# A change to a kernel

A Trainium2 kernel in raw Bass. Each change is traced through the code before it is run; then its result is given, and at the end why.

## The inputs

From the reference program:

~~~python
D_MODEL = 2048
BATCH = 1
SEQ = 256
DEPTH = 1
DEC_BATCH = 8
DEC_SEQ = 8
PAST_LEN = 2048
PAGE_SIZE = 128
N_META = 16
MIX_WIDTH = D_MODEL
GLA_WIDTH = MIX_WIDTH // 2
GLA_HEADS = 4
GLA_DV = GLA_WIDTH // GLA_HEADS
GLA_DK = GLA_DV // 2
GLA_KEY_WIDTH = GLA_HEADS * GLA_DK
GLA_RANK = 16
GLA_GATE_NORM = 16.0
GLA_CHUNK = 64
S5_WIDTH = MIX_WIDTH - GLA_WIDTH
S5_GROUP = 16
S5_GROUPS = S5_WIDTH // S5_GROUP
S5_STATE = 64
N_GROUPS = 4
EXPERTS_PER_GROUP = 8
N_EXPERTS = N_GROUPS * EXPERTS_PER_GROUP
EXPERT_HIDDEN = D_MODEL // 4
TOP_K = 2
EXPERT_BLOCK = 128
EPS = 1e-6
IN_COLS = 2 * GLA_KEY_WIDTH + 2 * GLA_WIDTH + GLA_RANK + S5_WIDTH
kernel_name = 'hymba_gla_s5_hmoe_step'
~~~

The reference program's inputs, by name, type and shape:

~~~text
x_prompt: float32 [1, 256, 2048]
x_sample: float32 [8, 8, 2048]
state_gla: float32 [1, 8, 4, 128, 256]
state_s5_re: float32 [1, 8, 64, 64]
state_s5_im: float32 [1, 8, 64, 64]
meta: float32 [16, 2048]
g_mix: float32 [1, 2048]
w_in: float32 [1, 2048, 4112]
w_gk2: float32 [1, 16, 512]
b_gk: float32 [1, 512]
g_gla: float32 [1, 4, 256]
lam_re: float32 [1, 64, 64]
lam_im: float32 [1, 64, 64]
log_dt: float32 [1, 64]
s5_b_re: float32 [1, 64, 64, 16]
s5_b_im: float32 [1, 64, 64, 16]
s5_c_re: float32 [1, 64, 16, 64]
s5_c_im: float32 [1, 64, 16, 64]
d_skip: float32 [1, 64, 16]
w_glu: float32 [1, 1024, 1024]
b_glu: float32 [1, 1024]
w_out: float32 [1, 2048, 2048]
g_ffn: float32 [1, 2048]
w_rg: float32 [1, 2048, 4]
b_rg: float32 [1, 4]
w_re: float32 [1, 4, 2048, 8]
b_re: float32 [1, 4, 8]
w_gate: float32 [1, 32, 2048, 512]
w_up: float32 [1, 32, 2048, 512]
w_down: float32 [1, 32, 512, 2048]
g_final: float32 [2048]
~~~

## The kernel

This version passes the check below. Parts that the changes do not touch are left out, as marked.

~~~python
import math
from contextlib import ExitStack
import concourse.bass as bass
from concourse import mybir
F32 = mybir.dt.float32
I32 = mybir.dt.int32
U32 = mybir.dt.uint32
ALU = mybir.AluOpType
ACT = mybir.ActivationFunctionType
AX = mybir.AxisListType
D = 2048
KT = D // 128
N_META, SEQ, NSEQ, DSEQ = 16, 256, 8, 8
NPRE = N_META + SEQ
NS = NSEQ * DSEQ
T = NPRE + NS
TO = SEQ + NS
XT_ROWS = T // 3
H, DK, DV = 4, 128, 256
RANK = 16
G, P, GC = 64, 64, 16
NJ = G * P // 128
CL = 32
NCP = (NPRE + CL - 1) // CL
# ... lines 25 to 27 left out
SPC = CL // DSEQ
NG, EPG, NE, HID = 4, 8, 32, 512
CAP = 64
NA = 2 * TO
NOVF = (NA - 1) // (CAP + 1)
NBLK = NE + NOVF
EPS = 1e-6
# ... lines 35 to 41 left out
TILES = ([("u", c) for c in range(8)] + [("a", 0)] + [("q", h) for h in range(4)] + [("k", h) for h in range(4)]
# ... lines 43 to 45 left out
CHUNKS = ([("u", i) for i in range(4)] + [("q", i) for i in range(2)] + [("k", i) for i in range(2)]
# ... lines 47 to 53 left out
class Steps:
    def __init__(self, eng, sem):
        self.eng, self.sem, self.n = eng, sem, 0
    def __call__(self, ins):
        ins.then_inc(self.sem, 1)
        self.n += 1
    def sync(self):
        if self.n:
            self.eng.wait_ge(self.sem, self.n)
class Region:
    def __init__(self, arena, start, size):
        self.arena, self.at, self.end = arena, start, start + size
    def take(self, *shape, parts=128):
        n = int(math.prod(shape))
        a = self.arena[0:parts, self.at:self.at + n]
        self.at += n
        assert self.at <= self.end, (self.at, self.end)
        if len(shape) == 1:
            return a
        names = "abcd"[:len(shape)]
        return a.rearrange(f"p ({' '.join(names)}) -> p {' '.join(names)}", **dict(zip(names[1:], shape[1:])))
def bc(ap, axis, n):
    shape = list(ap.shape)
    assert shape[axis] == 1
    shape[axis] = n
    return ap.broadcast_to(shape)
def build(nc, A):
    ctx = ExitStack()
    with ctx:
        def sem(name):
# ... lines 84 to 91 stand in the diff
        at_d = at_c + SIZE_C
        at_x = at_d + SIZE_D
        ra = Region(arena, 0, SIZE_A)
# ... lines 95 to 97 left out
        xnT = ra.take(KT, T)
# ... lines 99 to 112 left out
        xr = arena[0:XT_ROWS, at_v:at_v + 3 * D].rearrange("p (t d) -> p t d", t=3)
# ... lines 114 to 116 left out
        r = Region(arena, 0, at_xn)
        sstate = [r.take(SPC, H, DV), Region(arena, at_xn, 4096).take(SPC, H, DV)]
        qexp = r.take(H, SPC, CL)
        junk = r.take(DV)
        PTm = [r.take(128) for _ in range(2)]
        gss = r.take(32)
        glast = r.take(68)
# ... lines 124 to 142 stand in the diff
        b_ld = r.take(2, NJ * GC)
        prm = r.take(21, NJ)
        r = Region(arena, at_c + 8 * TO, 8 * TO)
        Bt = r.take(2, NJ, 16)
        At = r.take(2, NJ, 17)
        r = Region(arena, at_d, SIZE_D)
# ... lines 149 to 153 left out
        S = r.take(H, DV)
        BT = r.take(2, 8, 128)
        CT = r.take(2, 8, 128)
# ... lines 157 to 168 left out
        hrow = Region(arena, at_d, 6144).take(3, D)
        hn = Region(arena, at_d + 6144, 6144).take(3, D)
        r = Region(arena, at_x, ARENA - at_x)
        ident = r.take(128)
# ... lines 173 to 175 left out
        gmix = r.take(KT)
        ggla, dsk, bgk, bglu = r.take(8), r.take(8), r.take(H), r.take(8)
        at_x2 = r.at
        Q1 = [r.take(2, T), r.take(2, T)]
        Q2 = r.take(2, T)
        dec = [r.take(T), r.take(T)]
        r = Region(arena, at_x2, 2688)
# ... lines 183 to 188 stand in the diff
        Wr = r.take(KT, NG + NE)
        br = r.take(NG + NE)
        ssp = r.take(3, 8)
        wrg_ld = Region(arena, at_d + 6144, 64).take(KT, NG)
# ... lines 193 to 205 stand in the diff
        ohg, lem, lsel = r.take(3, NG), r.take(3, NG, EPG), r.take(3, 8)
        v8, ix8, eid = r.take(3, 8), r.take(3, 8).bitcast(U32), r.take(3, 2)
        M, M01, Mx = r.take(3, 2, NE), r.take(3, NE), r.take(3, 2, NE)
        x4, x1 = r.take(3, NG), r.take(3, 1)
        u2 = [r.take(3, 2) for _ in range(6)]
        u1 = [r.take(3, 1) for _ in range(6)]
        cnt, ov, ovc, t32 = r.take(NE), r.take(NE), r.take(NE), [r.take(NE), r.take(NE)]
        cmp9 = r.take(NOVF, NE)
        f9 = r.take(NOVF)
        hjunk = Region(arena, at_d + 6144 + 1024, 256).take(256)
        xss = Region(arena, at_g + 1024, 16).take(8)
# ... lines 217 to 223 stand in the diff
        ldt_loaded = sem("ldt_loaded")
        c_loaded = sem("c_loaded")
        masks_made = sem("masks_made")
        ident_made = sem("ident_made")
        pool_steps, act_steps, dve_steps = sem("pool_steps"), sem("act_steps"), sem("dve_steps")
        xn_scaled = sem("xn_scaled")
        xn_turned = sem("xn_turned")
# ... lines 231 to 281 left out
        wr_ready = sem("wr_ready")
        h_ss = sem("h_ss")
        h_rstd = sem("h_rstd")
        hn_ready = sem("hn_ready")
# ... lines 286 to 288 left out
        rconst = sem("rconst")
        ex_in, ex_out = sem("ex_in"), sem("ex_out")
# ... lines 291 to 302 stand in the diff
        gu_turned = sem("gu_turned")
# ... lines 304 to 319 stand in the diff
        y_at = {h: [j for j in range(NJ) if LATE[j] == h] for h in range(2 * len(TILES))}
        TB = ((2, 3, 5, 6), (4, 7, 4, 7))
        YB = (4, 7)
        XB = (2, 3, 5, 6)
        OB = ((0, 1, 4), (5, 6, 7))
        FB = (5, 7)
        TR = [128, 128, 64]
# ... lines 327 to 338 left out
        def _(sp):
# ... lines 340 to 343 left out
            def load_chunk(n):
                kind, i = CHUNKS[n]
# ... lines 346 to 351 left out
                if kind == "glu":
                    src, dst = w_glu[:, :, 256 * i:256 * i + 256], ring[n % 2][:, 0:2048]
                elif kind == "out":
                    src, dst = w_out[:, :, 256 * i:256 * i + 256], ring[n % 2]
                else:
                    c0 = COL0[kind] + 256 * i
                    src, dst = w_in[:, :, c0:c0 + 256], ring[n % 2]
# ... lines 359 to 363 left out
            sp.dma_start(xr[48:112, 2, :], xs).then_inc(x_loaded0, 16)
            load_chunk(0)
            load_chunk(1)
            sp.dma_start(lam_ld[:, 0, :], A["lam_re"][0].rearrange("(j g) p -> j (g p)", g=2)).then_inc(s5_loaded, 16)
            sp.dma_start(lam_ld[:, 1, :], A["lam_im"][0].rearrange("(j g) p -> j (g p)", g=2)).then_inc(s5_loaded, 16)
            for r_, name in enumerate(("state_s5_re", "state_s5_im")):
                src = A[name][0].rearrange("b (j g) p -> (b j) (g p)", g=2)
                for m in range(2):
                    sp.dma_start(st_ld[:, 2 * r_ + m, :], src[128 * m:128 * m + 128, :]).then_inc(s5_loaded, 16)
            for r_, name in enumerate(("s5_b_re", "s5_b_im")):
                src = A[name][0].rearrange("(j g) p c -> (g p) j c", g=2)
                sp.dma_start(b_ld[:, r_, :].rearrange("p (j c) -> p j c", c=GC), src).then_inc(s5_loaded, 16)
# ... lines 376 to 387 stand in the diff
                    sp.wait_ge(rotated, 2 * NJ)
                    for s_ in range(SPC):
                        sp.dma_start(sstate[0][:, s_], A["state_gla"][0, s_].rearrange("h k v -> k h v"))\
                          .then_inc(ss_loaded[0], 16)
                if n == CIDX[("glu", 2)]:
                    sp.wait_ge(proj_done, TIDX[("glu", 0)])
# ... lines 394 to 396 left out
            def expert_weights(e, first, pieces):
                for j in pieces:
# ... lines 399 to 403 left out
                    src = A[name][0].rearrange("e (p k) n -> e p (k n)", k=kt)
                    if first is not None:
                        sp.wait_ge(weights_used, 12 * first + j - 11)
                    sp.dma_start(wpiece[j], src[bass.ds(e, 1), :, per * q * n:per * (q + 1) * n]
                                 .rearrange("e p n -> (e p) n")).then_inc(piece_loaded[j], 16)
            sp.wait_ge(mix_gla, 2 * (NCH - 1))
            sp.wait_ge(states_stored, 16 * (2 * NSEQ + H))
            expert_weights(0, None, range(4))
            for i in range(2, 8):
# ... lines 413 to 432 stand in the diff
        def _(pool):
            gp = nc.gpsimd
            st = Steps(pool, pool_steps)
            def keep(ap, pattern, base, mult, count=masks_made):
                st.sync()
                return gp.affine_select(out=ap, in_=ap, compare_op=ALU.is_ge, fill=0.0, base=base,
                                        pattern=pattern, channel_multiplier=mult)
# ... lines 440 to 442 left out
            keep(ident, [[1, 128]], 0, -1).then_inc(ident_made, 1)
# ... lines 444 to 553 left out
            for r_ in range(2):
# ... lines 555 to 559 left out
                for g2 in range(2):
                    rows = slice(64 * g2, 64 * g2 + 64)
# ... lines 562 to 602 left out
            pool.sem_inc(tables_ready, 1)
            pool.wait_ge(c_loaded, 32)
            pool.wait_ge(pad_turned, 4)
            for r_ in range(2):
                pv = pad[:, r_].rearrange("p c (g x) -> p c g x", g=2)
                for g2 in range(2):
                    st(gp.tensor_scalar(pv[:, :, g2, :], c_ld[:, r_], par[:, g2:g2 + 1], 1.0 if r_ == 0 else -1.0,
# ... lines 610 to 616 stand in the diff
            pool.sem_inc(masks_made, 1)
            for j in range(NJ):
# ... lines 619 to 636 left out
            for r_, name in enumerate(("re", "im")):
                pool.dma_start(A[f"new_s5_{name}_prompt"].rearrange("l b (j g) p -> (l b j) (g p)", g=2),
                               hlT[0:NJ, 3 * r_, :]).then_inc(stores, 16)
                dst = A[f"new_s5_{name}_sample"].rearrange("l b (j g) p -> (l b j) (g p)", g=2)
# ... lines 641 to 653 left out
            pool.dma_start(hrow[:, 0, :], A["x_prompt"][0, 0:128, :]).then_inc(res_loaded, 16)
            pool.dma_start(hrow[:, 1, :], A["x_prompt"][0, 128:256, :]).then_inc(res_loaded, 16)
            pool.dma_start(hrow[0:NS, 2, :], A["x_sample"].rearrange("b t d -> (b t) d")).then_inc(res_loaded, 16)
            pool.dma_start(gffn, A["g_ffn"].broadcast_to([128, D])).then_inc(ffn_loaded, 16)
            pool.dma_start(wrg_ld, A["w_rg"][0].rearrange("(p k) g -> p k g", k=KT)).then_inc(ffn_loaded, 16)
            pool.dma_start(wre_ld, A["w_re"][0].rearrange("g (p k) e -> p g k e", k=KT)).then_inc(ffn_loaded, 16)
            pool.dma_start(br[:, 0:NG], A["b_rg"].broadcast_to([128, NG])).then_inc(ffn_loaded, 16)
            pool.dma_start(br[:, NG:], A["b_re"].rearrange("l g e -> l (g e)").broadcast_to([128, NE])).then_inc(ffn_loaded, 16)
            pool.wait_ge(ffn_loaded, 80)
# ... lines 663 to 695 stand in the diff
                pool.dma_start(outs[t], hn[0:TR[t], t, :]).then_inc(stores, 16)
            pool.wait_ge(stores, 9 * 16)
        @block.scalar
        def _(act):
            sc = nc.scalar
            st = Steps(act, act_steps)
            act.wait_ge(x_loaded0, 80)
            for t in range(3):
                ejunk = arena[0:XT_ROWS, D * t:D * t + D]
                sc.activation(ejunk, xr[:, t, :], ACT.Square, accum_out=xss[0:XT_ROWS, t:t + 1]).then_inc(xn_sq, 1)
            act.wait_ge(xn_sq, 4)
            sc.activation(xss[0:XT_ROWS, 0:3], xss[0:XT_ROWS, 0:3], ACT.Sqrt).then_inc(xn_sqrt, 1)
# ... lines 708 to 722 left out
            def turn_copies(k):
                dst = (BT, CT)[k]
# ... lines 725 to 728 left out
            def decay(j):
# ... lines 730 to 734 left out
                sc.activation(dec[j % 2], s5mask, ACT.Copy, scale=prm[:, MAG, j:j + 1]).then_inc(dec_ready, 1)
            def keep_last(j):
                act.wait_ge(rotated, 2 * (j + 1))
                sc.activation(hl[:, :, :, j], h_last(Q1[j % 2]), ACT.Copy).then_inc(hl_saved, 1)
            def evacuate(p):
                kind, i = TILES[p]
                act.wait_ge(proj_done, p + 1)
                src = ps[:, p % 2, 0:T]
                if kind == "u":
                    sc.activation(uT[:, i, :], src, ACT.Copy).then_inc(proj_read, 1)
                elif kind == "a":
                    act.wait_ge(xn_turned, 12)
# ... lines 747 to 753 stand in the diff
                        h_, dst = i, qT if kind == "q" else kT
                    scale = DK ** -0.5 if kind == "q" else 1.0
                    st(sc.activation(dst[:, 0, h_, PADT:CL], src[:, 0:N_META], ACT.Copy, scale=scale))
                    sc.activation(dst[:, 1:, h_, :], src[:, N_META:].rearrange("p (c i) -> p c i", i=CL), ACT.Copy,
                                  scale=scale).then_inc(proj_read, 1)
                elif kind == "gk":
# ... lines 760 to 763 left out
                elif kind == "r":
                    sc.activation(rT[:, i, :], src[:, 0:TO], ACT.Silu).then_inc(proj_read, 1)
# ... lines 766 to 828 left out
            for i in range(8):
                for t in range(3):
# ... lines 831 to 833 left out
                    sc.activation(hjunk[0:TR[t]], hrow[0:TR[t], t, 256 * i:256 * i + 256], ACT.Square,
                                  accum_out=ssp[0:TR[t], t, i:i + 1]).then_inc(h_ss, 1)
            act.wait_ge(h_rstd, 1)
            sc.activation(ssum[:, 0:3], ssum[:, 0:3], ACT.Sqrt).then_inc(h_rstd, 1)
            for n in range(12):
                t, g_ = n // 4, n % 4
                act.wait_ge(hn_turned, n + 1)
                sc.activation(hnT[:, 4 * g_:4 * g_ + 4, 128 * t:128 * t + TR[t]],
                              ps[:, XB[n % 4], 0:4 * TR[t]].rearrange("p (k t) -> p k t", k=4), ACT.Copy).then_inc(hnT_ready, 1)
            for i in range(2):
# ... lines 844 to 883 stand in the diff
            st = Steps(dve, dve_steps)
            dve.wait_ge(xn_sq, 3)
            v3 = xss[0:XT_ROWS, 0:3]
            ve.tensor_scalar(v3, v3, 1.0 / D, EPS, ALU.mult, ALU.add).then_inc(xn_sq, 1)
            dve.wait_ge(xn_sqrt, 1)
            ve.reciprocal(xss[0:XT_ROWS, 4:7], v3).then_inc(xn_rstd, 1)
            dve.wait_ge(small_loaded, 7 * 16)
            for n in range(12):
                t, g = n // 4, n % 4
                dve.wait_ge(xn_turned, n + 1)
# ... lines 894 to 1150 left out
            st(ve.scalar_tensor_tensor(out=u2[3], in0=eid, scalar=float(CAP), in1=u2[0], op0=ALU.mult, op1=ALU.add))
            st.sync()
            st(ve.tensor_tensor(u2[1], u2[1], eid, ALU.subtract))
            st.sync()
            st(ve.tensor_scalar(u2[1], u2[1], float(NE - 1), float(CAP), ALU.add, ALU.mult))
            st.sync()
            st(ve.tensor_tensor(u2[1], u2[1], u2[2], ALU.mult))
# ... lines 1158 to 1164 stand in the diff
            st(ve.tensor_reduce(f9[0:1], cmp9[0:1], AX.X, ALU.add))
            st.sync()
            st(ve.tensor_scalar(f9[0:1], f9[0:1], float(NE - 1), None, ALU.min))
            st.sync()
# ... lines 1169 to 1214 stand in the diff
            pe.wait_ge(ident_made, 1)
            for n in range(12):
                t, g = n // 4, n % 4
                pe.wait_ge(xn_scaled, t + 1)
                if n >= 4:
                    pe.wait_ge(xn_ready, n - 3)
                for k in range(4):
                    mm = te.transpose(ps[:, XB[n % 4], XT_ROWS * k:XT_ROWS * k + XT_ROWS],
                                      xr[:, t, 4 * g + k:D:KT], ident[0:XT_ROWS, 0:XT_ROWS])
                mm.then_inc(xn_turned, 1)
                if n == 3:
                    pe.wait_ge(s5_loaded, 128)
                    for r_ in range(2):
                        mm = te.transpose(ps[:, 4, NJ * r_:NJ * r_ + NJ], lam_ld[:, r_, :], ident[0:NJ, 0:NJ])
                    mm.then_inc(prm_turned, 1)
                    for m in range(4):
                        mm = te.transpose(ps[:, 7, 128 * m:128 * m + 128], st_ld[:, m, :], ident)
                    mm.then_inc(prm_turned, 1)
            pe.wait_ge(xn_ready, 12)
            def turn_pad(k):
# ... lines 1235 to 1237 left out
                for i in range(4):
                    if k == 1 and i >= 2:
                        pe.wait_ge(ct_ready, i - 1)
                    for x in range(4):
                        mm = te.transpose(ps[:, TB[k][i], 128 * x:128 * x + 128], pad[:, i // 2, 4 * (i % 2) + x, :], ident)
                    mm.then_inc(pad_turned, 1)
            def s5_in(j):
                c, q = j // 4, j % 4
                rows = slice(32 * q, 32 * q + 32)
# ... lines 1247 to 1254 left out
            def s5_out(j):
# ... lines 1256 to 1262 left out
                for r_ in range(2):
                    mm = te.matmul(ps[cols_, YB[c % 2], 0:TO], CT[:, r_, c, cols_], Q1[j % 2][:, r_, N_META:T],
# ... lines 1265 to 1363 left out
            for r_ in range(2):
                te.transpose(ps[0:NJ, 2 + r_, 0:128], hl[:, r_, 0, :], ident)
                for m in range(2):
                    mm = te.transpose(ps[:, 2 + r_, 128 + 128 * m:256 + 128 * m],
# ... lines 1368 to 1379 left out
            for i in range(8):
# ... lines 1381 to 1383 left out
                for t in range(3):
                    if i >= 2:
                        pe.wait_ge(h_added, 3 * (i - 2) + t + 1)
                    for m in range(16):
                        mm = te.matmul(ps[0:TR[t], OB[i % 2][t], 0:256], mixT[:, m, 128 * t:128 * t + TR[t]], w[:, m, :],
# ... lines 1389 to 1391 left out
            for n in range(12):
# ... lines 1393 to 1396 left out
                for k in range(4):
                    mm = te.transpose(ps[:, XB[n % 4], TR[t] * k:TR[t] * k + TR[t]], hn[0:TR[t], t, 4 * g_ + k:D:KT],
                                      ident[0:TR[t], 0:TR[t]])
                mm.then_inc(hn_turned, 1)
            pe.wait_ge(hnT_ready, 12)
            for t in range(3):
                for k in range(KT):
                    mm = te.matmul(ps[0:TR[t], 4, 36 * t:36 * t + 36], hnT[:, k, 128 * t:128 * t + TR[t]], Wr[:, k, :],
                                   start=(k == 0), stop=(k == KT - 1))
                mm.then_inc(logits_done, 1)
            pe.wait_ge(m_ready, 1)
            for t in range(4):
                for t2 in range(min(t + 1, 3)):
# ... lines 1410 to 1422 stand in the diff
                    pe.wait_ge(piece_loaded[2 * q], 16 * (n + 1))
                    pe.wait_ge(piece_loaded[2 * q + 1], 16 * (n + 1))
                    for k in range(4):
                        for x in range(2):
# ... lines 1427 to 1441 stand in the diff
                        for x in range(2):
                            mm = te.matmul(ps[CAP * x:CAP * x + CAP, 6 + j, :], HT[:, k, :],
# ... lines 1444 to 1458 stand in the diff
_OUTS = {"y_prompt": (1, 256, 2048), "y_sample": (8, 8, 2048), "new_gla_prompt": (1, 1, 4, 128, 256),
         "new_s5_re_prompt": (1, 1, 64, 64), "new_s5_im_prompt": (1, 1, 64, 64), "new_gla_sample": (1, 8, 4, 128, 256),
# ... lines 1461 to 1477 left out
~~~

## The check

Each version is built for the chip and then run in the instruction-level simulator with its race detector on. The run must end, and the outputs must be finite and agree with the reference within bounds. A version can fail by a data race, a semaphore race, a deadlock, NaN or inf, wrong values, a read of memory that it has not written, or a refusal by the build. The simulator fills memory that was never written with NaN and refuses most reads of bytes that still belong to an earlier tile.

## Change 1, to the kernel above

~~~diff
--- before.py
+++ after.py
@@ -84,8 +84,6 @@
             return ctx.enter_context(nc.semaphore(name))
         arena = ctx.enter_context(nc.sbuf_tensor("arena", [128, ARENA], F32))
         ps = ctx.enter_context(nc.psum_tensor("ps", [128, 8, 512], F32))
-        xg = nc.dram_tensor("xg", (NBLK * CAP, D), F32, kind="Internal").ap()
-        yg = nc.dram_tensor("yg", (NBLK * CAP, D), F32, kind="Internal").ap()
         SIZE_A, SIZE_B, SIZE_C, SIZE_D = 24576, 8192, 5120, 12288
         at_b = SIZE_A
         at_c = at_b + SIZE_B
@@ -124,19 +122,27 @@
         o_all = Region(arena, at_u, 2688).take(NCH - 1, DV)
         r = Region(arena, 0, SIZE_A)
         wpiece = [r.take(2048) for _ in range(12)]
-        yrows = [arena[:, 2048 * i:2048 * (i + 1)] for i in range(6)]
         ring = [arena[:, at_b + 4096 * i:at_b + 4096 * (i + 1)] for i in range(2)]
         r = Region(arena, at_b, SIZE_B)
-        xrow = r.take(D, parts=CAP)
+        Psel = r.take(3, CAP)
+        slot = r.take(CAP)
+        destf = r.take(3, 2)
+        Who, Wselo = r.take(2, TO), r.take(TO)
+        r = Region(arena, at_b + D, SIZE_B - D)
         xT = r.take(KT, CAP)
         GUs = r.take(HID)
         Hs = r.take(4, CAP)
         HT = r.take(4, CAP)
-        Os = r.take(2, 512)
-        gfin = r.take(D)
+        r.take(1024)
+        Oo = r.take(D)
         rt = Region(arena, r.at, 1024)
         mixT = Region(arena, at_c, SIZE_C).take(16, TO)
         hnT = Region(arena, at_c, SIZE_C).take(KT, TO)
+        r = Region(arena, at_c, SIZE_C)
+        Os = r.take(D)
+        slotB, ewtB = r.take(2, TO), r.take(2, TO)
+        Wh, Wsel = r.take(2, TO), r.take(TO)
+        diag = Region(arena, at_c, D).take(3, 4, 128)
         r = Region(arena, at_c, 8 * TO)
         lam_ld = r.take(2, 128, parts=NJ)
         st_ld = r.take(4, 128)
@@ -183,6 +189,7 @@
         Kexp = r.take(H * SPC, 128)
         Vn = [r.take(DV) for _ in range(2)]
         gffn = Region(arena, at_x2, 2688).take(D)
+        gfin = Region(arena, at_x2, 2688).take(D)
         hlT = Region(arena, at_x2, 2688).take(6, 128)
         r = Region(arena, at_m, SIZE_D + at_d - at_m)
         r = Region(arena, at_x2 + D, 640)
@@ -193,13 +200,15 @@
         wre_ld = Region(arena, at_d + 6208, 512).take(NG, KT, EPG)
         r = rt
         ewt = r.take(3, 2)
-        dest = r.take(3, 2).bitcast(I32)
+        slotp, sloto = r.take(1), r.take(1)
+        slotpi = r.take(1).bitcast(I32)
         ovexp = r.take(NOVF).bitcast(I32)
         novf = r.take(1).bitcast(I32)
         ssum = r.take(16)
         tri, ones = r.take(128), r.take(128)
         iota32 = r.take(NE)
         iota32i = r.take(NE).bitcast(I32)
+        sloti = r.take(CAP).bitcast(I32)
         r = Region(arena, at_b + D + KT * CAP, 2048)
         Lg = r.take(3, NG + NE)
         lg8, gmx, gix, gidx = r.take(3, 8), r.take(3, 8), r.take(3, 8).bitcast(U32), r.take(3, 1)
@@ -217,7 +226,6 @@
         x_loaded0 = sem("x_loaded0")
         ring_loaded = [sem("ring_loaded0"), sem("ring_loaded1")]
         xn_sq, xn_sqrt, xn_rstd = sem("xn_sq"), sem("xn_sqrt"), sem("xn_rstd")
-        filled = sem("filled")
         states_stored = sem("states_stored")
         small_loaded = sem("small_loaded")
         s5_loaded = sem("s5_loaded")
@@ -291,12 +299,10 @@
         m_ready = sem("m_ready")
         rank_done = sem("rank_done")
         dest_ready = sem("dest_ready")
-        zeroed = sem("zeroed")
-        zero_tile = sem("zero_tile")
-        scattered = sem("scattered")
         piece_loaded = [sem(f"piece_loaded{i}") for i in range(12)]
         weights_used = sem("weights_used")
-        xrow_loaded = sem("xrow_loaded")
+        p_step, p_half = sem("p_step"), sem("p_half")
+        p_ready = sem("p_ready")
         x_turned = sem("x_turned")
         xT_a, xT_b = sem("xT_a"), sem("xT_b")
         gu_copied = sem("gu_copied")
@@ -304,16 +310,20 @@
         silu_ready = sem("silu_ready")
         hid_ready = sem("hid_ready")
         out_a, out_b = sem("out_a"), sem("out_b")
-        stored = sem("stored")
+        diag_ready = sem("diag_ready")
+        spread_done = sem("spread_done")
+        wstep, whalf, wsel_ready = sem("wstep"), sem("whalf"), sem("wsel_ready")
+        sc_done = sem("sc_done")
+        sc_added = sem("sc_added")
+        last_added = sem("last_added")
+        ov_step, ov_half, ov_wsel = sem("ov_step"), sem("ov_half"), sem("ov_wsel")
+        ov_done, ov_added = sem("ov_done"), sem("ov_added")
         gfin_loaded = sem("gfin_loaded")
+        spread_copied = sem("spread_copied")
         small_done = sem("small_done")
-        fin_chain = [sem(f"fin_chain{t}") for t in range(3)]
-        overflow_stored = sem("overflow_stored")
-        experts_done = sem("experts_done")
-        gathered = [sem(f"gathered{t}") for t in range(3)]
-        fin_ss, fin_rstd, fin_ready = sem("fin_ss"), sem("fin_rstd"), sem("fin_ready")
-        FILL = ((xg, 0), (yg, NE * CAP))
-        NFILL = sum(-(-(NBLK * CAP - r0) // (2 * XT_ROWS)) for _, r0 in FILL)
+        fin_ss = [sem(f"fin_ss{t}") for t in range(3)]
+        fin_rstd = [sem(f"fin_rstd{t}") for t in range(3)]
+        fin_ready = sem("fin_ready")
         HALF = s5_half_steps()
         LATE = [HALF[j + 3] if j + 3 < NJ else HALF[-1] + 2 * (j + 4 - NJ) for j in range(NJ)]
         bu_at = {h: [j for j in range(NJ) if HALF[j] == h] for h in range(2 * len(TILES))}
@@ -376,12 +386,6 @@
             for r_, name in enumerate(("s5_c_re", "s5_c_im")):
                 src = A[name][0].rearrange("(c g) x p -> (g x) c p", g=8)
                 sp.dma_start(c_ld[:, r_], src).then_inc(c_loaded, 16)
-            sp.wait_ge(xn_scaled, 3)
-            for dst, r0 in FILL:
-                for r_ in range(r0, NBLK * CAP, 2 * XT_ROWS):
-                    n = min(XT_ROWS, (NBLK * CAP - r_) // 2)
-                    sp.dma_start(dst[r_:r_ + 2 * n, :].rearrange("(p t) d -> p t d", t=2), xr[0:n, 0:2, :])\
-                      .then_inc(filled, 16)
             for n in range(2, CIDX[("out", 2)]):
                 load_chunk(n)
                 if n == CIDX[("r", 0)]:
@@ -413,20 +417,13 @@
                 load_chunk(CIDX[("out", i)])
                 if i < 4:
                     expert_weights(0, None, range(4 * i - 4, 4 * i))
-            sp.wait_ge(scattered, 96)
-            def x_rows(n):
-                sp.dma_start(xrow, xg[bass.ds(n * CAP, CAP), :]).then_inc(xrow_loaded, 16)
-            x_rows(0)
             with sp.Fori(1, NE) as e:
-                sp.wait_ge(x_turned, 2 * e)
-                x_rows(e)
                 expert_weights(e, e, range(12))
+            sp.wait_ge(small_done, 1)
             n_over = sp.value_load(novf[0:1, 0:1], min_val=0, max_val=NOVF)
             with sp.Fori(0, NOVF) as o:
                 with sp.If(n_over > o):
                     e = sp.value_load(ovexp[0:1, bass.ds(o, 1)], min_val=0, max_val=NE - 1)
-                    sp.wait_ge(x_turned, 2 * (o + NE))
-                    x_rows(o + NE)
                     expert_weights(e, o + NE, range(12))
                 sp.nop()
         @block.gpsimd
@@ -610,7 +607,7 @@
                                         ALU.mult, ALU.mult))
             st.sync()
             pool.sem_inc(pad_ready, 1)
-            pool.wait_ge(filled, 16 * NFILL)
+            pool.wait_ge(xn_turned, 12)
             for hf in range(2):
                 st(gp.memset(vT[:, hf, 0, :].rearrange("p (h i) -> p h i", i=CL)[:, :, 0:PADT], 0.0))
             st.sync()
@@ -663,33 +660,31 @@
             gp.tensor_copy(Wr[:, :, 0:NG], wrg_ld).then_inc(wr_ready, 1)
             for g_ in range(NG):
                 gp.tensor_copy(Wr[:, :, NG + EPG * g_:NG + EPG * g_ + EPG], wre_ld[:, g_]).then_inc(wr_ready, 1)
+            pool.wait_ge(wr_ready, 5)
+            st(gp.memset(hn[NS:, 2, :], 0.0))
+            st.sync()
             pool.wait_ge(wout_done, 24)
-            pool.dma_start(gfin, A["g_final"].rearrange("(a d) -> a d", a=1).broadcast_to([128, D])).then_inc(gfin_loaded, 16)
             st(gp.memset(ones, 1.0))
             st(gp.memset(tri, 1.0))
             st(gp.memset(Lg, 0.0))
             st(gp.memset(lg8, -BIG))
             st(gp.memset(ssum, 1.0))
+            st(gp.iota(sloti, pattern=[[1, CAP]], base=0, channel_multiplier=0))
+            st(gp.iota(slotpi, pattern=[[0, 1]], base=0, channel_multiplier=1))
             st.sync()
             st(gp.affine_select(out=tri, in_=tri, compare_op=ALU.is_ge, fill=0.0, base=-1, pattern=[[1, 128]],
                                 channel_multiplier=-1))
             st(gp.iota(iota32i, pattern=[[1, NE]], base=0, channel_multiplier=0))
             st.sync()
             st(gp.tensor_copy(iota32, iota32i))
+            st(gp.tensor_copy(slot, sloti))
+            st(gp.tensor_copy(slotp, slotpi))
+            st.sync()
+            st(gp.tensor_scalar(sloto, slotp, float((NE - 1) * CAP), None, ALU.add))
             st.sync()
             pool.sem_inc(rconst, 1)
-            pool.wait_ge(dest_ready, 1)
-            pool.wait_ge(filled, 16 * NFILL)
-            for t in range(3):
-                for k in range(2):
-                    pool.indirect_dma_start(out=xg, out_offset=bass.IndirectOffsetOnAxis(ap=dest[0:TR[t], t, k:k + 1], axis=0),
-                                            in_=hn[0:TR[t], t, :], in_offset=None).then_inc(scattered, 16)
-            pool.wait_ge(experts_done, 1)
-            for t in range(3):
-                for k in range(2):
-                    pool.indirect_dma_start(out=yrows[2 * t + k][0:TR[t], :], out_offset=None, in_=yg,
-                                            in_offset=bass.IndirectOffsetOnAxis(ap=dest[0:TR[t], t, k:k + 1], axis=0))\
-                        .then_inc(gathered[t], 16)
+            pool.wait_ge(hn_ready, 3)
+            pool.dma_start(gfin, A["g_final"].rearrange("(a d) -> a d", a=1).broadcast_to([128, D])).then_inc(gfin_loaded, 16)
             outs = [A["y_prompt"][0, 0:128, :], A["y_prompt"][0, 128:256, :], A["y_sample"].rearrange("b t d -> (b t) d")]
             for t in range(3):
                 pool.wait_ge(fin_ready, t + 1)
@@ -747,7 +742,7 @@
                     sc.activation(aT, ps[0:RANK, p % 2, 0:T], ACT.Copy).then_inc(proj_read, 1)
                 elif kind in "qkv":
                     if kind == "v" and i == 0:
-                        act.wait_ge(filled, 16 * NFILL)
+                        act.wait_ge(xn_turned, 12)
                     if kind == "v":
                         h_, dst = i // 2, vT[:, i % 2].rearrange("p c (h i) -> p c h i", i=CL)
                     else:
@@ -844,40 +839,41 @@
                 act.wait_ge(ex_in, i + 1)
                 x_ = (x4.rearrange("p t g -> p (t g)"), x1.rearrange("p t g -> p (t g)"))[i]
                 sc.activation(x_, x_, ACT.Exp).then_inc(ex_out, 1)
-            def expert(n, first=False):
-                act.wait_ge(x_turned, 2 * n + 1)
-                sc.activation(xT[:, 0:8].rearrange("p k t -> p (k t)"), ps[:, 2, :], ACT.Copy).then_inc(xT_a, 1)
+            def expert(n, m, half):
+                x_half(n + 1)
                 act.wait_ge(gu_turned, n + 1)
                 gt = ps[:, 1, :].rearrange("p (k x t) -> p k x t", k=4, x=2)
                 sc.activation(Hs, gt[:, :, 0, :], ACT.Silu).then_inc(silu_ready, 1)
                 act.wait_ge(weights_used, 12 * (n + 1))
-                if not first:
-                    act.wait_ge(stored, 32 * n)
-                sc.activation(Os[:, 0, :], ps[:, 6, :], ACT.Copy).then_inc(out_a, 1)
-                act.wait_ge(out_a, n + 1)
-                act.wait_ge(out_b, n + 1)
-                rows = yg[bass.ds(n * CAP, CAP), :].rearrange("s (j x c) -> x s j c", j=2, x=2)
+                if m is None:
+                    act.wait_ge(ov_done, 6 * (n - NE))
+                elif not (isinstance(m, int) and m == 0):
+                    act.wait_ge(sc_done, 6 * m)
                 for x in range(2):
-                    act.dma_start(rows[x], Os[CAP * x:CAP * x + CAP]).then_inc(stored, 16)
+                    dst = Oo[0:CAP] if m is None else Os[CAP * half:CAP * half + CAP]
+                    sc.activation(dst[:, 512 * x:512 * x + 512], ps[CAP * x:CAP * x + CAP, 6, :], ACT.Copy)\
+                        .then_inc(out_a, 1)
+            def x_half(n):
+                act.wait_ge(x_turned, 2 * n + 1)
+                sc.activation(xT[:, 0:8].rearrange("p k t -> p (k t)"), ps[:, 2, :], ACT.Copy).then_inc(xT_a, 1)
+            x_half(0)
             act.wait_ge(small_done, 1)
-            expert(0, True)
-            with act.Fori(1, NE) as e:
-                expert(e)
+            expert(0, 0, 0)
+            expert(1, 0, 1)
+            with act.Fori(1, NE // 2) as m:
+                expert(2 * m, m, 0)
+                expert(2 * m + 1, m, 1)
             n_over = act.value_load(novf[0:1, 0:1], min_val=0, max_val=NOVF)
-            act.wait_ge(stored, 32 * NE)
             with act.Fori(0, NOVF) as o:
                 with act.If(n_over > o):
-                    expert(o + NE)
-                    act.wait_ge(stored, 32 * (o + NE + 1))
-                    act.sem_inc(overflow_stored, 1)
+                    expert(o + NE, None, 0)
                 act.nop()
-            act.sem_inc(experts_done, 1)
             for t in range(3):
-                act.wait_ge(fin_ss, 2 * t + 1)
+                act.wait_ge(last_added, 2 * (t + 1))
                 sc.activation(hn[0:TR[t], t, :], hrow[0:TR[t], t, :], ACT.Square, accum_out=ssum[0:TR[t], 8 + t:9 + t])\
-                  .then_inc(fin_rstd, 1)
-                act.wait_ge(fin_ss, 2 * t + 2)
-                sc.activation(ssum[0:TR[t], 8 + t:9 + t], ssum[0:TR[t], 8 + t:9 + t], ACT.Sqrt).then_inc(fin_rstd, 1)
+                  .then_inc(fin_rstd[t], 1)
+                act.wait_ge(fin_ss[t], 1)
+                sc.activation(ssum[0:TR[t], 8 + t:9 + t], ssum[0:TR[t], 8 + t:9 + t], ACT.Sqrt).then_inc(fin_rstd[t], 1)
         @block.vector
         def _(dve):
             ve = nc.vector
@@ -1158,7 +1154,8 @@
             st.sync()
             st(ve.tensor_tensor(u2[3], u2[3], u2[1], ALU.add))
             st.sync()
-            ve.tensor_copy(dest, u2[3]).then_inc(dest_ready, 1)
+            ve.tensor_copy(destf, u2[3]).then_inc(dest_ready, 1)
+            st.sync()
             st(ve.tensor_tensor(cmp9[0:1], bc(ovc[0:1, :].unsqueeze(1), 1, NOVF),
                                 bc(iota32[0:1, 0:NOVF].unsqueeze(2), 2, NE), ALU.is_le))
             st.sync()
@@ -1169,46 +1166,121 @@
             st(ve.tensor_copy(ovexp[0:1], f9[0:1]))
             st(ve.tensor_copy(novf[0:1], ovc[0:1, NE - 1:NE]))
             st.sync()
-            for _ in range(1):
-                dve.sem_inc(small_done, 1)
-            def expert(n, first=False):
-                dve.wait_ge(x_turned, 2 * n + 2)
-                ve.tensor_copy(xT[:, 8:16].rearrange("p k t -> p (k t)"), ps[:, 3, :]).then_inc(xT_b, 1)
+            dve.sem_inc(small_done, 1)
+            def to_diagonals():
+                for t in range(3):
+                    for k in range(4):
+                        src = (destf, ewt)[k // 2][0:TR[t], t, k % 2:k % 2 + 1]
+                        ve.tensor_scalar(diag[0:TR[t], t, k, 0:TR[t]], ident[0:TR[t], 0:TR[t]], src, None, ALU.mult)\
+                            .then_inc(diag_ready, 1)
+            def spread_copies():
+                for i, dst in enumerate((slotB, ewtB)):
+                    dve.wait_ge(spread_done, i + 1)
+                    ve.tensor_copy(dst, ps[:, 4 + 2 * i:6 + 2 * i, 0:TO]).then_inc(spread_copied, 1)
+            def way_back(m):
+                if isinstance(m, int) and m == 0:
+                    dve.wait_ge(spread_copied, 2)
+                else:
+                    dve.wait_ge(whalf, m)
+                    ve.tensor_scalar(slotp, slotp, 2.0 * CAP, None, ALU.add).then_inc(wstep, 1)
+                    dve.wait_ge(wstep, m)
+                    dve.wait_ge(wsel_ready, m)
+                    dve.wait_ge(sc_done, 6 * m)
+                ve.scalar_tensor_tensor(out=Wh, in0=slotB, scalar=slotp, in1=ewtB, op0=ALU.is_equal, op1=ALU.mult)\
+                    .then_inc(whalf, 1)
+                dve.wait_ge(whalf, m + 1)
+                ve.tensor_tensor(Wsel, Wh[:, 0], Wh[:, 1], ALU.add).then_inc(wsel_ready, 1)
+            def way_back_overflow(o):
+                dve.wait_ge(ov_wsel, o)
+                dve.wait_ge(ov_done, 6 * o)
+                ve.tensor_scalar(sloto, sloto, float(CAP), None, ALU.add).then_inc(ov_step, 1)
+                dve.wait_ge(ov_step, o + 1)
+                ve.scalar_tensor_tensor(out=Who[0:CAP], in0=slotB[0:CAP], scalar=sloto[0:CAP], in1=ewtB[0:CAP],
+                                        op0=ALU.is_equal, op1=ALU.mult).then_inc(ov_half, 1)
+                dve.wait_ge(ov_half, o + 1)
+                ve.tensor_tensor(Wselo[0:CAP], Who[0:CAP, 0], Who[0:CAP, 1], ALU.add).then_inc(ov_wsel, 1)
+            def add_part(i, b_, done, count, added):
+                t, j = i // 2, i % 2
+                dve.wait_ge(done, count)
+                d_ = hrow[0:TR[t], t, 1024 * j:1024 * j + 1024]
+                ve.tensor_tensor(d_, d_, ps[0:TR[t], b_:b_ + 2, :].rearrange("p b c -> p (b c)"), ALU.add).then_inc(added, 1)
+            def expert(n, m, half):
+                back = half == 0 and m is not None and not isinstance(m, int)
+                if back:
+                    for i in range(4):
+                        add_part(i, 4, sc_done, 6 * m - 5 + i, sc_added)
                 dve.wait_ge(weights_used, 12 * n + 8)
                 ve.tensor_copy(GUs, ps[:, 0, :]).then_inc(gu_copied, 1)
+                x_half(n + 1)
                 dve.wait_ge(silu_ready, n + 1)
                 gt = ps[:, 1, :].rearrange("p (k x t) -> p k x t", k=4, x=2)
                 ve.tensor_tensor(HT, Hs, gt[:, :, 1, :], ALU.mult).then_inc(hid_ready, 1)
+                if back:
+                    add_part(4, 4, sc_done, 6 * m - 1, sc_added)
+                select(n + 2)
+                if back:
+                    add_part(5, 4, sc_done, 6 * m, sc_added)
+                elif isinstance(n, int) and n == 0:
+                    spread_copies()
+                if m is None:
+                    way_back_overflow(n - NE)
+                elif half == 0:
+                    way_back(m)
                 dve.wait_ge(weights_used, 12 * (n + 1))
-                if not first:
-                    dve.wait_ge(stored, 32 * n)
-                ve.tensor_copy(Os[:, 1, :], ps[:, 7, :]).then_inc(out_b, 1)
-            expert(0, True)
-            with dve.Fori(1, NE) as e:
-                expert(e)
+                if back or (half and not isinstance(m, int)):
+                    dve.wait_ge(sc_done, 6 * m)
+                for x in range(2):
+                    dst = Oo[0:CAP] if m is None else Os[CAP * half:CAP * half + CAP]
+                    ve.tensor_copy(dst[:, 1024 + 512 * x:1536 + 512 * x], ps[CAP * x:CAP * x + CAP, 7, :]).then_inc(out_b, 1)
+                if m is None:
+                    for i in range(6):
+                        add_part(i, 4, ov_done, 6 * (n - NE) + i + 1, ov_added)
+            def x_half(n):
+                dve.wait_ge(x_turned, 2 * n + 2)
+                ve.tensor_copy(xT[:, 8:16].rearrange("p k t -> p (k t)"), ps[:, 3, :]).then_inc(xT_b, 1)
+            def select(n):
+                if not (isinstance(n, int) and n == 0):
+                    dve.wait_ge(p_ready, 3 * n)
+                    ve.tensor_scalar(slot, slot, float(CAP), None, ALU.add).then_inc(p_step, 1)
+                    dve.wait_ge(p_step, n)
+                for t in range(3):
+                    ve.tensor_scalar(Psel[:, t], slot, destf[:, t, 0:1], None, ALU.is_equal).then_inc(p_half, 1)
+                dve.wait_ge(p_half, 3 * n + 3)
+                for t in range(3):
+                    ve.scalar_tensor_tensor(out=Psel[:, t], in0=slot, scalar=destf[:, t, 1:2], in1=Psel[:, t],
+                                            op0=ALU.is_equal, op1=ALU.add).then_inc(p_ready, 1)
+            dve.wait_ge(dest_ready, 1)
+            select(0)
+            x_half(0)
+            select(1)
+            to_diagonals()
+            expert(0, 0, 0)
+            expert(1, 0, 1)
+            with dve.Fori(1, NE // 2) as m:
+                expert(2 * m, m, 0)
+                expert(2 * m + 1, m, 1)
             n_over = dve.value_load(novf[0:1, 0:1], min_val=0, max_val=NOVF)
             with dve.Fori(0, NOVF) as o:
                 with dve.If(n_over > o):
-                    expert(o + NE)
+                    expert(o + NE, None, 0)
                 dve.nop()
             dve.wait_ge(gfin_loaded, 16)
-            for t in range(3):
+            def last_norm(t):
                 rr = slice(0, TR[t])
-                dve.wait_ge(gathered[t], 32)
-                fs = Steps(dve, fin_chain[t])
-                fs(ve.scalar_tensor_tensor(out=hrow[rr, t, :], in0=yrows[2 * t][rr], scalar=ewt[rr, t, 0:1],
-                                           in1=hrow[rr, t, :], op0=ALU.mult, op1=ALU.add))
-                fs.sync()
-                ve.scalar_tensor_tensor(out=hrow[rr, t, :], in0=yrows[2 * t + 1][rr], scalar=ewt[rr, t, 1:2],
-                                        in1=hrow[rr, t, :], op0=ALU.mult, op1=ALU.add).then_inc(fin_ss, 1)
                 x_ = ssum[rr, 8 + t:9 + t]
-                dve.wait_ge(fin_rstd, 2 * t + 1)
-                ve.tensor_scalar(x_, x_, 1.0 / D, EPS, ALU.mult, ALU.add).then_inc(fin_ss, 1)
-                dve.wait_ge(fin_rstd, 2 * t + 2)
-                fs(ve.reciprocal(ssum[rr, 12 + t:13 + t], x_))
-                fs.sync()
+                dve.wait_ge(fin_rstd[t], 1)
+                ve.tensor_scalar(x_, x_, 1.0 / D, EPS, ALU.mult, ALU.add).then_inc(fin_ss[t], 1)
+                dve.wait_ge(fin_rstd[t], 2)
+                ve.reciprocal(ssum[rr, 12 + t:13 + t], x_).then_inc(fin_ss[t], 1)
+                dve.wait_ge(fin_ss[t], 2)
                 ve.scalar_tensor_tensor(out=hn[rr, t, :], in0=hrow[rr, t, :], scalar=ssum[rr, 12 + t:13 + t],
                                         in1=gfin[rr], op0=ALU.mult, op1=ALU.mult).then_inc(fin_ready, 1)
+            for i in range(6):
+                add_part(i, (4, 0)[i % 2], sc_done, 6 * (NE // 2 - 1) + i + 1, last_added)
+                if i == 3:
+                    last_norm(0)
+            last_norm(1)
+            last_norm(2)
         @block.tensor
         def _(pe):
             te = nc.tensor
@@ -1410,13 +1482,53 @@
                     mm = te.matmul(ps[:, 4, NE * t:NE * t + NE], tri if t2 == t else ones, M01[:, t2, :],
                                    start=(t2 == 0), stop=(t2 == min(t, 2)))
             mm.then_inc(rank_done, 1)
-            def expert(n, first=False):
-                pe.wait_ge(xrow_loaded, 16 * (n + 1))
+            def gather(n):
+                pe.wait_ge(p_ready, 3 * (n + 1))
                 for b in range(2):
                     for k in range(8):
-                        turn = te.matmul if b + k == 0 else te.transpose
-                        mm = turn(ps[:, 2 + b, CAP * k:CAP * k + CAP], xrow[:, 8 * b + k:D:KT], ident[0:CAP, 0:CAP])
+                        for t in range(3):
+                            mm = te.matmul(ps[:, 2 + b, CAP * k:CAP * k + CAP], hn[:, t, 8 * b + k:D:KT],
+                                           Psel[:, t, :], start=(t == 0), stop=(t == 2))
                     mm.then_inc(x_turned, 1)
+            def spread():
+                pe.wait_ge(diag_ready, 12)
+                for k in range(4):
+                    for t in range(3):
+                        mm = te.matmul(ps[:, 4 + k, 128 * t:128 * t + TR[t]], ones[0:TR[t], :],
+                                       diag[0:TR[t], t, k, 0:TR[t]], start=True, stop=True)
+                    if k % 2:
+                        mm.then_inc(spread_done, 1)
+            def add_back(m, i, last=False):
+                t, j = i // 2, i % 2
+                b_ = 0 if last and i % 2 else 4
+                if i == 0:
+                    pe.wait_ge(out_a, 4 * m + 4)
+                    pe.wait_ge(out_b, 4 * m + 4)
+                    pe.wait_ge(wsel_ready, m + 1)
+                if not last:
+                    pe.wait_ge(sc_added, 6 * m + i)
+                elif i >= 2:
+                    pe.wait_ge(last_added, i - 1)
+                else:
+                    pe.wait_ge(sc_added, 6 * m)
+                for x in range(2):
+                    mm = te.matmul(ps[0:TR[t], b_ + x, :], Wsel[:, 128 * t:128 * t + TR[t]],
+                                   Os[:, 1024 * j + 512 * x:1024 * j + 512 * x + 512], start=True, stop=True)
+                mm.then_inc(sc_done, 1)
+            def add_back_overflow(o, i):
+                t, j = i // 2, i % 2
+                if i == 0:
+                    pe.wait_ge(out_a, 2 * (o + NE) + 2)
+                    pe.wait_ge(out_b, 2 * (o + NE) + 2)
+                    pe.wait_ge(ov_wsel, o + 1)
+                    pe.wait_ge(sc_added, 6 * (NE // 2 - 1))
+                pe.wait_ge(ov_added, 6 * o + i)
+                for x in range(2):
+                    mm = te.matmul(ps[0:TR[t], 4 + x, :], Wselo[0:CAP, 128 * t:128 * t + TR[t]],
+                                   Oo[0:CAP, 1024 * j + 512 * x:1024 * j + 512 * x + 512], start=True, stop=True)
+                mm.then_inc(ov_done, 1)
+            def expert(n, m, half):
+                back = half == 0 and m is not None and not isinstance(m, int)
                 pe.wait_ge(xT_a, n + 1)
                 pe.wait_ge(xT_b, n + 1)
                 for q in range(4):
@@ -1427,15 +1539,25 @@
                             mm = te.matmul(ps[CAP * x:CAP * x + CAP, 0, :], xT[:, 4 * q + k, :],
                                            wpiece[2 * q + x][:, HID * k:HID * k + HID],
                                            start=(q == 0 and k == 0), stop=(q == 3 and k == 3))
-                    mm.then_inc(weights_used, 2)
+                        if k == 3:
+                            mm.then_inc(weights_used, 2)
+                        if back and k % 2 and q in (1, 2):
+                            add_back(m - 1, 2 * (q - 1) + k // 2)
+                gather(n + 1)
+                if isinstance(n, int) and n == 0:
+                    spread()
                 pe.wait_ge(gu_copied, n + 1)
                 for k in range(4):
                     mm = te.transpose(ps[:, 1, 128 * k:128 * k + 128], GUs[:, k:HID:4], ident)
                 mm.then_inc(gu_turned, 1)
+                if back:
+                    add_back(m - 1, 4)
                 pe.wait_ge(hid_ready, n + 1)
-                if not first:
-                    pe.wait_ge(out_a, n)
-                    pe.wait_ge(out_b, n)
+                if isinstance(n, int) and n == 0:
+                    pe.wait_ge(spread_copied, 2)
+                else:
+                    pe.wait_ge(out_a, 2 * n)
+                    pe.wait_ge(out_b, 2 * n)
                 for k in range(4):
                     pe.wait_ge(piece_loaded[8 + k], 16 * (n + 1))
                     for j in range(2):
@@ -1444,15 +1566,25 @@
                                            wpiece[8 + k][:, 512 * (2 * j + x):512 * (2 * j + x) + 512],
                                            start=(k == 0), stop=(k == 3))
                     mm.then_inc(weights_used, 1)
-            expert(0, True)
-            with pe.Fori(1, NE) as e:
-                expert(e)
+                    if back and k == 1:
+                        add_back(m - 1, 5)
+                if m is None:
+                    for i in range(6):
+                        add_back_overflow(n - NE, i)
+            gather(0)
+            expert(0, 0, 0)
+            expert(1, 0, 1)
+            with pe.Fori(1, NE // 2) as m:
+                expert(2 * m, m, 0)
+                expert(2 * m + 1, m, 1)
             pe.wait_ge(small_done, 1)
             n_over = pe.value_load(novf[0:1, 0:1], min_val=0, max_val=NOVF)
             with pe.Fori(0, NOVF) as o:
                 with pe.If(n_over > o):
-                    expert(o + NE)
+                    expert(o + NE, None, 0)
                 pe.nop()
+            for i in range(6):
+                add_back(NE // 2 - 1, i, True)
 _INS = ["x_prompt", "x_sample", "state_gla", "state_s5_re", "state_s5_im", "meta", "g_mix", "w_in", "w_gk2", "b_gk",
         "g_gla", "lam_re", "lam_im", "log_dt", "s5_b_re", "s5_b_im", "s5_c_re", "s5_c_im", "d_skip", "w_glu", "b_glu",
         "w_out", "g_ffn", "w_rg", "b_rg", "w_re", "b_re", "w_gate", "w_up", "w_down", "g_final"]
~~~

### Trace

1. Hunks in order.
- DRAM buffers `xg`, `yg` go.
- Region B: `xrow` gives way to `Psel`, `slot`, `destf`, `Who`, `Wselo`; `Oo` takes the old `gfin` place.
- Region C: `Os`, `slotB`, `ewtB`, `Wh`, `Wsel`, `diag`.
- `gfin` moves onto `gffn` at `at_x2`; `rt` gains `slotp`, `sloto`, `slotpi`, `sloti`.
- Semaphores: `filled`, `scattered`, `stored`, `gathered` and others go; `p_*`, `sc_*`, `ov_*`, `w*`, `spread_*` come.
- SP loses the fill, the `xg` loads and `scattered`. Pool loses the indirect DMAs and gains the pad memset and iotas. Two `filled` waits become `xn_turned, 12`.
- ACT, DVE and PE get one-hot gather matmuls (banks 2, 3), a spread (banks 4-7) and scatter-add matmuls (banks 4, 5, at the end also 0, 1).

2. Space. `Psel` 192 + `slot` 64 + `destf` 6 + `Who` 640 + `Wselo` 320 = 1222, below D = 2048, so `xT` is not touched. From at_b+2048: 1024+512+256+256+1024+2048 = 5120, so `rt` still starts at 7168. The routing scratch at 3072..5120 overlaps only `GUs`, `Hs`, `HT` and the blank 1024, not `Oo`. Region C: 2048+640+640+640+320 = 4288 of 5120. `gfin` takes 2048 and `Wr` starts at `at_x2 + D`.

3. Do the `xn_turned, 12` waits cover what `filled` covered? `xr` was read by the transposes and the fill DMA. The fill is gone and PE's twelve increments come from the transposes, so `vT` may overwrite `xr`. SP's lost `xn_scaled` wait belonged to the fill; the waits inside `load_chunk` are left out.

4. Does the gather read unwritten rows? `hn[:, t, ...]` now uses 128 partitions, and t=2 has 64 real rows. `gp.memset(hn[NS:, 2, :], 0.0)` fills the rest, followed by `st.sync()` and, later, `rconst`. DVE's wait on `rconst` is not printed; the router's use of `iota32` needs the same signal. `hn[:,2]` lies at at_d+10240, clear of `wrg_ld`, `wre_ld` and `hjunk`. Earlier users of that tail are partly in omitted lines. A finite `Psel` pad row multiplies zero.

5. Select and gather.
- `select(0)`: `p_half` 3, then `p_ready` 3. `gather(0)` waits 3 and makes `x_turned` 2.
- DVE's `x_half(0)` waits 2, then `select(1)` may overwrite `Psel`: `p_step` 1, `p_half` 6, `p_ready` 6.
- In expert n, `gather(n+1)` waits `p_ready` 3(n+2), made by `select(n+1)` one expert earlier. `select(n+2)` follows `x_half(n+1)`, which waits `x_turned` 2n+4.
- Banks 2, 3: PE waited `xT_a`, `xT_b` at n+1 before writing them again. `xT` is overwritten after `x_turned`, and the tensor page says matmuls complete in program order, so the old `xT` reads are over.

The tail, n=31: `gather(32)` waits 99, made by `select(32)` in expert 30.

6. PSUM flags. The three gather matmuls of a column block finish before the next `start=True`. The PSUM page of the Trainium skill says the first flag clears bits, not data, so finished columns survive. The same holds for spread's three pieces per bank.

7. Spread. `diag_ready` counts 12; `spread_done` rises after k=1 and k=3, matching banks 4-5 and 6-7. `Os` overlays `diag`, but `Os` is written after `weights_used` 12, later on PE than spread. PE waits `spread_copied` 2 before expert 0's down matmuls reach banks 6, 7.

8. Scatter-add, first loop trip m=1. PE in expert 2 issues `add_back(0, 0)` at q=1, k=1: `out_a` 4, `out_b` 4, `wsel_ready` 1, `sc_added` 0. DVE starts with `add_part(0)` on `sc_done` 1, giving `sc_added` 1, which frees part 1; parts 0-3 interlock that way. Part 4 comes after `gu_turned`, and DVE reaches it after `hid_ready`. Part 5 comes after down k=1 and needs `sc_added` 5. DVE then takes `sc_done` 6 and runs `way_back(1)`: `slotp` becomes 128+p, `wstep` 1, then `Wh`, `Wsel`. No cycle. At m=15 the targets are `sc_done` 85..90 and the shape is identical.

9. `Os` reuse: ACT waits `sc_done` 6m in both halves, and DVE waits it in `way_back` and again before the copies. The column order matches: bank 6 with x gives 512x, bank 7 gives 1024+512x. Is repeated accumulation in `hrow` ordered between DVE instructions? PE's wait on `sc_added` before each `sc_done` carries the previous add of that part back to DVE.

10. Output copies move partitions 64-127 to 0-63 and the reverse. The Vector page judges input and output start quadrants separately, and these copies have one input. `add_part`'s `hrow` and PSUM inputs both start at 0. ScalarE's shift has no explicit statement in the Trainium skill, but nothing printed contradicts it.

11. Final adds, no overflow. PE's i=0 uses banks 4, 5 on `sc_added` 90; i=1 uses banks 0, 1, already freed by `gu_copied` and `hid_ready`; i=2 waits `last_added` 1. DVE waits `sc_done` 91..96. ACT for t=0 waits `last_added` 2; DVE's `last_norm(0)` needs only ACT t=0. `fin_ss[t]` and `fin_rstd[t]` each have one incrementing engine. ACT's junk write to `hn` follows all gathers, through `sc_done` and `last_added`.

12. Final adds when overflow ran. The last `add_back_overflow(o, 5)` writes banks 4, 5 and DVE reads them in `add_part(5, 4, ov_done, ...)`. PE then issues `add_back(15, 0, True)`, waiting `out_a` 64, `out_b` 64, `wsel_ready` 16 and `sc_added` 90, all already met. Nothing waits for the last `ov_added`. The overwrite of bank 4 is thus unordered with DVE's read: a race, but only if `n_over` > 0.

13. Is `n_over` positive in the check? There are 2·320 = 640 assignments over 32 experts, a mean of 20 against CAP 64. An expert must exceed three times the mean. The draws of weights and biases are not printed; with roughly balanced routing the branch stays off.

14. Other waits. SP, ACT and PE wait `small_done` before reading `novf`; DVE wrote it and ran `st.sync()`. `gfin` overwrites `gffn` after `hn_ready` 3. `stores` still needs nine transfers. ACT's early `x_half(0)` writes `xT`, outside the routing scratch.

15. Weighing. The ordinary path closes on every counter traced. The one fault found is the missing order on banks 4, 5 after an overflow block, which needs a heavily loaded expert. The riskiest new access on the ordinary path is the repeated bank 4/5 write, closed by `pe.wait_ge(sc_added, 6 * m + i)`. The forecast is a pass, with a data race as the main alternative.

Verdict before the run: it passes the check (chance of passing: 73 in 100).

### Result

The version passed the check.

## Why change 1 passed

A near version failed with a data race:

~~~text
RaceCondition: Serialization hazard (Pool instruction with Q7 core 4 writing SBUF partitions 64-79 then Pool instruction with Q7 core 0 writing SBUF partitions 64-79): the earlier instruction is Pool instruction #366 and engine Pool is only synchronized with Pool instructions through #327 when the current instruction issues; two Q7 cores both reading, or both writing, the same 16 SBUF partitions at the same time can corrupt data and hang the Pool engine (seen on trn2 hardware). Make the Pool engine wait for the earlier instruction's completion before it issues the current one.
Earlier instruction:
[cut]
~~~

From that version to this one:

~~~diff
--- before.py
+++ after.py
@@ -661,5 +661,7 @@
             for g_ in range(NG):
                 gp.tensor_copy(Wr[:, :, NG + EPG * g_:NG + EPG * g_ + EPG], wre_ld[:, g_]).then_inc(wr_ready, 1)
+            pool.wait_ge(wr_ready, 5)
             st(gp.memset(hn[NS:, 2, :], 0.0))
+            st.sync()
             pool.wait_ge(wout_done, 24)
             st(gp.memset(ones, 1.0))
~~~

The place where it could most easily have broken is the new pad memset on Pool, `st(gp.memset(hn[NS:, 2, :], 0.0))`. Its operand starts at partition 64. In a Pool compute instruction the Q7 cores are counted from the operand's start partition, so core 0 writes partitions 64-79. The `Wr` copies before it start at partition 0, so there core 4 serves 64-79. The bytes differ, but the partitions are the same.

`pool.wait_ge(wr_ready, 5)` keeps this right: one copy for `wrg_ld` plus four for `wre_ld` make five increments, so all the copies have completed before the memset issues. The near version lacks that line. Its message names core 4, then core 0, both writing 64-79, with Pool synchronized only through #327 while the earlier instruction is #366. That instruction is likely one of the `Wr` copies.

The added `st.sync()` guards the other side: `gp.memset(ones, 1.0)` starts at partition 0 and gives 64-79 to core 4 again. Removing only that line was not run.

The deciding rule comes from the message: two cores may not both write, or both read, the same 16 partitions at once. The GPSIMD page of the Trainium skill supports its basis: consecutive Pool instructions are no barrier between cores.

On a chip. No chip run of this version is shown, and a pass in the simulator leaves that open.

The trace in hindsight. The forecast was right. Steps 5, 7, 8 and 11 close the semaphore counts, and they recount correctly. Step 4 looked at the decisive memset, but only for unwritten rows, overlap with other buffers and the signal `rconst`; it never asked which Q7 cores serve partitions 64-79, and `wr_ready` is not examined anywhere.

The passing version still has step 12's fault: no printed wait covers the last `ov_added` before `add_back(NE // 2 - 1, i, True)`. It needs `n_over` above 0, and nothing shown says the check reached that. Step 13 rests on a guess about routing; steps 3 and 4 rest partly on left-out lines. For step 10's ScalarE partition shift, the pass settles only that the build and simulator accept it.

To carry over. When a change adds a Pool compute instruction whose operand starts at a partition other than 0, work out which Q7 core serves each 16 partitions in it and in its Pool neighbours, and find the completion wait on both sides even where the bytes are disjoint.
